# A change to a kernel

A Trainium2 kernel in Tile for eight cores. Each change is traced through the code before it is run; then its result is given, and at the end why.

## The inputs

From the reference program:

~~~python
D_MODEL = 2048
BATCH = 1
SEQ = 512
DEPTH = 1
CONV_WIDTH = D_MODEL // 2
ATTN_WIDTH = D_MODEL - CONV_WIDTH
DIFF_HEAD_DIM = 64
V_HEAD_DIM = 2 * DIFF_HEAD_DIM
N_DIFF_HEADS = ATTN_WIDTH // V_HEAD_DIM
CONV_KERNEL = 31
D_FF = -(-8 * D_MODEL // (3 * 256)) * 256
IN_WIDTH = 2 * CONV_WIDTH + 3 * ATTN_WIDTH
Q_BLOCK = 128
EPS = 1e-6
LN_EPS = 1e-5
kernel_name = "hymba_conformer_conv_diff_attn_swiglu"
_first_inputs = setup_float32
_narrow_inputs = setup_float32
~~~

The reference program's inputs, by name, type and shape, before any split over the cores:

~~~text
x: bfloat16 [1, 512, 2048]
norm1_g: bfloat16 [1, 2048]
w_in: bfloat16 [1, 2048, 5120]
conv_w: bfloat16 [1, 31, 1024]
conv_b: bfloat16 [1, 1024]
conv_ln_g: bfloat16 [1, 1024]
conv_ln_b: bfloat16 [1, 1024]
lam_q1: bfloat16 [1, 64]
lam_k1: bfloat16 [1, 64]
lam_q2: bfloat16 [1, 64]
lam_k2: bfloat16 [1, 64]
subln_g: bfloat16 [1, 128]
w_out: bfloat16 [1, 2048, 2048]
norm2_g: bfloat16 [1, 2048]
w_gate: bfloat16 [1, 2048, 5632]
w_up: bfloat16 [1, 2048, 5632]
w_down: bfloat16 [1, 5632, 2048]
final_g: bfloat16 [2048]
~~~

## The kernel

This version passes the check below.

~~~python
import numpy as np
import ml_dtypes
import concourse.bass as bass
import concourse.tile as tile
from concourse import mybir
BF = mybir.dt.bfloat16
F32 = mybir.dt.float32
AF = mybir.ActivationFunctionType
OP = mybir.AluOpType
AX = mybir.AxisListType
MESH = ("core_a", "core_b", "hbm")
GROUPS = [list(range(8))]
EPS = 1e-6
LN_EPS = 1e-5
def input_shard_spec():
    return {
        "conv_w": (None, None, MESH),
        "conv_b": (None, MESH),
        "conv_ln_g": (None, MESH),
        "conv_ln_b": (None, MESH),
        "norm2_g": (None, MESH),
        "w_out": (None, None, MESH),
        "w_gate": (None, None, MESH),
        "w_up": (None, None, MESH),
        "w_down": (None, MESH, None),
    }
def _constants():
    p = np.arange(128)
    ident = np.eye(128, dtype=np.float32)
    mask = np.where(p[None, :] <= p[:, None], 0.0, -1e30).astype(np.float32)
    sel = np.zeros((128, 8, 128), np.float32)
    for r in range(8):
        for t in range(16):
            for g in range(8):
                sel[16 * r + t, g, 8 * t + g] = 1.0
    rep = np.zeros((128, 128), np.float32)
    for g in range(8):
        rep[g, g::8] = 1.0
    grp = (p[:, None] // 8 == p[None, :] // 8).astype(np.float32)
    selb = np.zeros((128, 4, 128), np.float32)
    for i in range(4):
        selb[i, i] = 1.0
        selb[4 + i, i] = 1.0
    small = np.concatenate([ident, mask, rep, selb.reshape(128, 512)], 1).astype(ml_dtypes.bfloat16)
    return small, sel.reshape(128, 1024).astype(ml_dtypes.bfloat16), grp
def kernel(tc, ins, outs):
    nc = tc.nc
    V, A, PE, PO, SP = nc.vector, nc.scalar, nc.tensor, nc.gpsimd, nc.sync
    out = outs[0]
    c_small, c_sel, c_grp = _constants()
    d_small = nc.inline_tensor(c_small, name="c_small")
    d_sel = nc.inline_tensor(c_sel, name="c_sel")
    d_grp = nc.inline_tensor(c_grp, name="c_grp")
    with (
        tc.sbuf_pool(name="w", bufs=1) as wp,
        tc.sbuf_pool(name="o1", bufs=1) as o1,
        tc.sbuf_pool(name="o2", bufs=1) as o2,
        tc.sbuf_pool(name="o3", bufs=1) as o3,
        tc.sbuf_pool(name="o4", bufs=1) as o4,
        tc.sbuf_pool(name="o5", bufs=1) as o5,
        tc.sbuf_pool(name="s", bufs=1) as sp,
        tc.sbuf_pool(name="r", bufs=2) as rp,
        tc.psum_pool(name="acc", bufs=4) as pacc,
        tc.psum_pool(name="tp", bufs=2) as ptp,
        tc.psum_pool(name="sc", bufs=2) as psc,
    ):
        pid = SP.partition_id()
        pidv = V.partition_id()
        w_in = o2.tile([128, 16, 5, 128], BF, name="w_in", offset=0)
        w_out = wp.tile([128, 16, 256], BF, name="w_out")
        w_g = wp.tile([128, 16, 2, 704], BF, name="w_g")
        w_m = wp.tile([128, 16, 2, 64], BF, name="w_m")
        xt = o1.tile([128, 2, 2048], BF, name="xt", offset=0)
        xown = wp.tile([128, 4, 256], BF, name="xown")
        small = wp.tile([128, 3, 128], BF, name="small")
        selb = wp.tile([8, 4, 128], BF, name="selb")
        sel = wp.tile([128, 8, 128], BF, name="sel")
        grp = wp.tile([128, 128], F32, name="grp")
        vecs = wp.tile([6, 128], BF, name="vecs")
        vecw = wp.tile([31, 128], BF, name="vecw")
        vec1 = wp.tile([16, 128], BF, name="vec1")
        lamv = wp.tile([1, 4, 64], BF, name="lamv")
        fg8 = wp.tile([8, 256], BF, name="fg8")
        ident, maskt, rep = small[:, 0, :], small[:, 1, :], small[:, 2, :]
        x = ins["x"]
        win_v = ins["w_in"][0, :, :].rearrange("(t p) (j c) -> p t j c", p=128, j=5)
        A.dma_start(out=small[:, 0, :], in_=d_small[:, 0:128])
        A.dma_start(out=vec1[:], in_=ins["norm1_g"][:, :].flatten().rearrange("(a b) -> a b", b=128))
        A.dma_start(out=xt[:, 1, :], in_=x[0, 128:256, :])
        A.dma_start(out=vecw[:], in_=ins["conv_w"][0, :, :])
        for t in range(1):
            for c in range(2):
                SP.dma_start(out=xt[:, t, 1024 * c:1024 * c + 1024], in_=x[0, t * 128:(t + 1) * 128, 1024 * c:1024 * c + 1024])
        row = 0
        for nm, n, eng in (("norm2_g", 2, PO), ("conv_b", 1, PO), ("conv_ln_g", 1, PO), ("conv_ln_b", 1, PO), ("subln_g", 1, PO)):
            eng.dma_start(out=vecs[row:row + n, :], in_=ins[nm][:, :].flatten().rearrange("(a b) -> a b", b=128))
            row += n
        PO.dma_start(out=selb[:].rearrange("p a b -> p (a b)"), in_=d_small[0:8, 384:896])
        PO.dma_start(out=small[:, 1:3, :].rearrange("p a b -> p (a b)"), in_=d_small[:, 128:384])
        def load_in(js, n):
            for k in range(0, 16, n):
                for j in range(js.start, js.stop):
                    SP.dma_start(out=w_in[:, k:k + n, j, :], in_=win_v[:, k:k + n, j, bass.ds(pid * 128, 128)])
        xown_v = x[0, :, :].rearrange("(t p) c -> p t c", p=128)
        SP.dma_start(out=xown[:, 2:4, :], in_=xown_v[:, 2:4, bass.ds(pid * 256, 256)])
        load_in(slice(0, 2), 4)
        load_in(slice(2, 4), 4)
        for i, nm in enumerate(("lam_q1", "lam_k1", "lam_q2", "lam_k2")):
            SP.dma_start(out=lamv[:, i, :], in_=ins[nm][:, :])
        load_in(slice(4, 5), 4)
        def load_late():
            PO.memset(w_out[0:1, 0, 0:2], 0.0)
            SP.dma_start(out=w_out[:], in_=ins["w_out"][0, :, :].rearrange("(t p) c -> p t c", p=128))
            SP.dma_start(out=xown[:, 0:2, :], in_=xown_v[:, 0:2, bass.ds(pid * 256, 256)])
            SP.dma_start(out=fg8[:], in_=ins["final_g"][:].rearrange("(a b) -> a b", b=256))
            SP.dma_start(out=sel[:].rearrange("p a b -> p (a b)"), in_=d_sel[:, :])
            SP.dma_start(out=grp[:], in_=d_grp[:, :])
        def load_gu(q, js, gate=True):
            for j in js:
                nm = ("w_gate", "w_up")[j]
                if gate:
                    PO.memset(w_g[0:1, 4 * q, j, 0:2], 0.0)
                SP.dma_start(out=w_g[:, 4 * q:4 * q + 4, j, :],
                             in_=ins[nm][0, 512 * q:512 * q + 512, :].rearrange("(t p) c -> p t c", p=128))
        xT = o1.tile([128, 16, 256], BF, name="xT", offset=16384)
        xTb = o1.tile([128, 8, 2, 256], BF, name="xTb", offset=24576)
        xTv = [xT[:], xTb[:].rearrange("p a b c -> p (a b) c")]
        xTo = sp.tile([128, 2, 256], BF, name="xTo")
        ss_src = sp.tile([128, 2], F32, name="ss_src")
        ss_dst = sp.tile([128, 8, 2], F32, name="ss_dst")
        g1o = sp.tile([128, 2], F32, name="g1o")
        junko = sp.tile([128, 256], BF, name="junko")
        junk = o3.tile([128, 2048], BF, name="junk", offset=0)
        ssx = sp.tile([128, 4], F32, name="ssx")
        rsx = sp.tile([128, 4], F32, name="rsx")
        sv = sp.tile([128, 53], F32, name="sv")
        g1, g2, conv_b, ln_g, ln_b, subg, cw = (sv[:, 0:16], sv[:, 16:18], sv[:, 18:19], sv[:, 19:20],
                                                sv[:, 20:21], sv[:, 21:22], sv[:, 22:53])
        cwh = sp.tile([128, 31], F32, name="cwh")
        lnh = sp.tile([128, 2], F32, name="lnh")
        sub8 = sp.tile([128, 1], F32, name="sub8")
        diag = sp.tile([128, 31, 128], BF, name="diag")
        ones = sp.tile([128, 128], BF, name="ones")
        lams = sp.tile([128, 2], F32, name="lams")
        nlam = sp.tile([128, 1], F32, name="nlam")
        fg = sp.tile([128, 256], F32, name="fg")
        hpad = sp.tile([128, 542], BF, name="hpad")
        qT = sp.tile([128, 512], BF, name="qT")
        kT = sp.tile([128, 512], BF, name="kT")
        vt = sp.tile([128, 4, 128], BF, name="vt")
        H = range(2)
        mixT = [[o4.tile([128, 8, 256], BF, name=f"mixT{h}{i}", offset=8192 * h + 4096 * i) for i in range(2)] for h in H]
        hT = [o5.tile([128, 8, 2, 256], BF, name=f"hT{h}", offset=8192 * h) for h in H]
        st_src = [sp.tile([128, 4], F32, name=f"st_src{h}") for h in H]
        st_dst = [sp.tile([128, 8, 4], F32, name=f"st_dst{h}") for h in H]
        xs_src = [sp.tile([128, 2], F32, name=f"xs_src{h}") for h in H]
        xs_dst = [sp.tile([128, 8, 2], F32, name=f"xs_dst{h}") for h in H]
        avg = sp.tile([128, 2], BF, name="avg")
        mconv = [sp.tile([128, 256], BF, name=f"mconv{h}") for h in H]
        mattn = [sp.tile([128, 256], BF, name="mattn")] * 2
        hown = [sp.tile([128, 2, 256], BF, name=f"hown{h}") for h in H]
        fin_src = {}
        V.memset(ones[:], 1.0)
        V.memset(avg[:, 0:1], 1.0 / 1024)
        V.memset(avg[:, 1:2], 1.0 / 2048)
        V.memset(hpad[:, 0:30], 0.0)
        nhalf = sp.tile([128, 4], F32, name="nhalf")
        V.memset(nhalf[:], -0.5)
        def pw(o, i):
            PO.tensor_tensor(out=o, in0=i, in1=nhalf[:, 0:i.shape[1]], op=OP.pow)
        hl = sp.tile([128, 8], BF, name="hl")
        hlx = sp.tile([128, 8], BF, name="hlx")
        V.memset(hlx[:], 0.0)
        def tpf(name):
            return ptp.tile([128, 512], F32, name=name, tag="tp")
        def acc(name):
            return pacc.tile([128, 512], F32, name=name, tag="acc")
        def tps():
            return ptp.tile([128, 1024], BF, name="tpb", tag="tp")
        def scb(name):
            return psc.tile([128, 512], F32, name=name, tag="sc")
        def prep_g1():
            p = tps()
            PE.transpose(p[:, 0:16], vec1[:], ident[0:16, 0:16])
            V.tensor_copy(out=sv[:, 0:16], in_=p[:, 0:16])
        def prep_cw():
            p = tps()
            PE.transpose(p[:, 0:31], vecw[:], ident[0:31, 0:31])
            V.tensor_copy(out=sv[:, 22:53], in_=p[:, 0:31])
            V.tensor_scalar(out=cwh[:], in0=cw, scalar1=0.5, scalar2=None, op0=OP.mult)
        def prep_vec():
            p = tps()
            PE.transpose(p[:, 0:6], vecs[:], ident[0:6, 0:6])
            V.tensor_copy(out=sv[:, 16:22], in_=p[:, 0:6])
            V.tensor_scalar(out=lnh[:], in0=sv[:, 19:21], scalar1=0.5, scalar2=None, op0=OP.mult)
            V.tensor_scalar(out=sub8[:], in0=subg, scalar1=0.8, scalar2=None, op0=OP.mult)
        def prep_lam():
            pl = tpf("pl")
            PE.matmul(pl[:, 0:256], lhsT=ones[0:1, :], rhs=lamv[:].rearrange("p a b -> p (a b)"), start=True, stop=True)
            lsb = rp.tile([128, 4, 64], F32, name="lsb", tag="f32", bufs=6)
            V.tensor_copy(out=lsb[:].rearrange("p a b -> p (a b)"), in_=pl[:, 0:256])
            lamt = rp.tile([128, 4, 64], F32, name="lamt", tag="f32", bufs=6)[:, 0:2, :]
            for i in range(2):
                V.tensor_tensor(out=lamt[:, i, :], in0=lsb[:, 2 * i, :], in1=lsb[:, 2 * i + 1, :], op=OP.mult)
            V.reduce_sum(out=lams[:], in_=lamt, axis=AX.X)
            le = rp.tile([128, 2], F32, name="le")
            A.activation(out=le[:], in_=lams[:], func=AF.Exp)
            V.tensor_tensor(out=nlam[:], in0=le[:, 1:2], in1=le[:, 0:1], op=OP.subtract)
            V.tensor_scalar(out=nlam[:], in0=nlam[:], scalar1=-0.2, scalar2=None, op0=OP.add)
        def prep_fg():
            pf = tpf("pf")
            PE.matmul(pf[:, 0:256], lhsT=rep[0:8, :], rhs=fg8[:], start=True, stop=True)
            A.copy(out=fg[:], in_=pf[:, 0:256])
        def prep_diag(js, eng):
            for j in js:
                eng.tensor_scalar(out=diag[:, j, :], in0=ident, scalar1=cw[:, j:j + 1], scalar2=0.5, op0=OP.mult, op1=OP.mult)
        def hilo(v, n, hl):
            V.tensor_copy(out=hl[:, 0:n], in_=v)
            V.tensor_tensor(out=hl[:, 4:4 + n], in0=v, in1=hl[:, 0:n], op=OP.subtract)
        def hl_row(hl):
            p = tps()
            PE.transpose(p[0:8, 0:128], hl[:], ident)
            row = rp.tile([8, 128], BF, name="row")
            A.copy(out=row[:], in_=p[0:8, 0:128])
            return row
        def bcast(ps, row, n):
            for i in range(n):
                PE.matmul(ps[:, 128 * i:128 * i + 128], lhsT=selb[:, i, :], rhs=row[:], start=True, stop=True)
        def norm_x(t):
            A.activation(out=junk[:], in_=xt[:, t, :], func=AF.Square, accum_out=ssx[:, t:t + 1])
        def rs_x(h):
            v = rsx[:, 2 * h:2 * h + 2]
            if h == 1:
                V.reduce_sum(out=ssx[:, 2:4], in_=ss_dst[:].rearrange("p r f -> p f r"), axis=AX.X)
            V.tensor_scalar(out=v, in0=ssx[:, 2 * h:2 * h + 2], scalar1=1.0 / 2048, scalar2=EPS, op0=OP.mult, op1=OP.add)
            pw(v, v)
        def rs_xb(h):
            rs_xhl(h)
            rs_xrow()
        def rs_xhl(h):
            hilo(rsx[:, 2 * h:2 * h + 2], 2, hlx)
        def rs_xrow():
            lst["x"] = hl_row(hlx)
        def rs_x2(h):
            ps = tpf("prx")
            bcast(ps, lst["x"], 2)
            A.copy(out=rsb[:, 256 * h:256 * h + 256], in_=ps[:, 0:256])
        def xpose(t, hf):
            xpose_cp(t, hf, xpose_pe(t, hf))
        def xpose_pe(t, hf):
            p = pacc.tile([128, 1024], BF, name="xp", tag="acc")
            pv = p[:].rearrange("p (k t) -> p k t", k=8)
            for i in range(8):
                kt = 8 * hf + i
                PE.transpose(pv[:, i, :], xt[:, t, 128 * kt:128 * kt + 128], ident)
            return pv
        def xpose_cp(t, hf, pv):
            ks = slice(8 * hf, 8 * hf + 8)
            V.tensor_tensor(out=xT[:, ks, 128 * t:128 * t + 128], in0=pv,
                            in1=g1[:, ks].unsqueeze(2).to_broadcast([128, 8, 128]), op=OP.mult)
        def own_x():
            p = tps()
            for t in range(2):
                for ct in range(2):
                    PE.transpose(p[:, 256 * ct + 128 * t:256 * ct + 128 * t + 128], xown[:, 2 + t, 128 * ct:128 * ct + 128], ident)
            V.tensor_copy(out=g1o[:], in_=sv[:, bass.ds(pidv * 2, 2)])
            for ct in range(2):
                V.tensor_scalar(out=xTo[:, ct, :], in0=p[:, 256 * ct:256 * ct + 256], scalar1=g1o[:, ct:ct + 1], scalar2=None, op0=OP.mult)
            for t in range(2):
                A.activation(out=junko[:], in_=xown[:, 2 + t, :], func=AF.Square, accum_out=ss_src[:, t:t + 1])
        def own_send(cc, sem):
            inc = cc.remote_dma_broadcast_einops(xTb[:].rearrange("p a b c -> p a (b c)"), xTo[:].rearrange("p b c -> p (b c)"),
                                                 remote_sem=sem, repeat="R p f -> S p R f")
            inc += cc.remote_dma_broadcast_einops(ss_dst[:], ss_src[:], remote_sem=sem, repeat="R p f -> S p R f")
            cc.wait_inc(sem, inc, acquire=[xTb[:], ss_dst[:]])
        def in_mm(h, kt, js):
            for j in js:
                if j < 4:
                    bank, o = inp[h][j // 2], 256 * (j % 2)
                    PE.matmul(bank[:, o:o + 256], lhsT=w_in[:, kt, j, :], rhs=xTv[h][:, kt, :],
                              start=kt == 0 and j % 2 == 0, stop=kt == 15, skip_group_check=True)
                else:
                    for t in range(2):
                        ts = slice(128 * t, 128 * t + 128)
                        PE.matmul(inp[h][2][:, 128 * t:128 * t + 128], lhsT=xTv[h][:, kt, ts], rhs=w_in[:, kt, 4, :],
                                  start=kt == 0 and t == 0, stop=kt == 15, skip_group_check=True)
        def fin_ag(h):
            p = inp[h][0]
            hs = slice(256 * h, 256 * h + 256)
            gs = rp.tile([128, 256], F32, name="gs", tag="f32", bufs=6)
            V.tensor_tensor(out=gs[:], in0=p[:, 256:512], in1=rsb[:, hs], op=OP.mult)
            th = rp.tile([128, 256], F32, name="th", tag="f32", bufs=6)
            A.activation(out=th[:], in_=gs[:], func=AF.Tanh, scale=0.5)
            ar = rp.tile([128, 256], F32, name="ar", tag="f32", bufs=6)
            V.tensor_tensor(out=ar[:], in0=p[:, 0:256], in1=rsb[:, hs], op=OP.mult)
            V.scalar_tensor_tensor(out=hpad[:, 30 + 256 * h:286 + 256 * h], in0=th[:], scalar=1.0, in1=ar[:],
                                   op0=OP.add, op1=OP.mult)
        def fin_qk(h):
            hs = slice(256 * h, 256 * h + 256)
            for j, dst in enumerate((qT, kT)):
                V.tensor_tensor(out=dst[:, hs], in0=inp[h][1][:, 256 * j:256 * j + 256], in1=rsb[:, hs], op=OP.mult)
        def fin_v(h):
            for t in range(2):
                g = 2 * h + t
                A.activation(out=vt[:, g, :], in_=inp[h][2][:, 128 * t:128 * t + 128], func=AF.Copy, scale=rsx[:, g:g + 1])
        inp = {}
        cst = {}
        lst = {}
        NPE = (31, 21)
        side = {}
        def conv_dve(h, lo, hi):
            if lo == NPE[h]:
                side[h] = rp.tile([128, 256], F32, name="cd", bufs=1)
            cd = side[h]
            for j in range(lo, hi):
                src = hpad[:, j + 256 * h:j + 256 * h + 256]
                if j == NPE[h]:
                    V.tensor_scalar(out=cd[:], in0=src, scalar1=cwh[:, j:j + 1], scalar2=conv_b, op0=OP.mult, op1=OP.add)
                else:
                    V.scalar_tensor_tensor(out=cd[:], in0=src, scalar=cwh[:, j:j + 1], in1=cd[:], op0=OP.mult, op1=OP.add)
        def conv(h, lo, hi):
            if lo == 0:
                cst[h] = acc("pc")
            pc = cst[h]
            for j in range(lo, hi):
                PE.matmul(pc[:, 0:256], lhsT=diag[:, j, :], rhs=hpad[:, j + 256 * h:j + 256 * h + 256],
                          start=j == 0, stop=j == NPE[h] - 1)
        def conv_evac(h):
            pc = cst[h]
            c32 = rp.tile([128, 256], F32, name="c32", tag="f32", bufs=6)
            c16 = [rp.tile([128, 256], BF, name=f"c16{i}", bufs=1) for i in range(2)]
            if h in side:
                V.tensor_tensor(out=c32[:], in0=side[h][:], in1=pc[:, 0:256], op=OP.add)
                A.activation(out=c16[1][:], in_=c32[:], func=AF.Square)
                A.copy(out=c16[0][:], in_=c32[:])
            else:
                A.activation(out=c16[1][:], in_=pc[:, 0:256], func=AF.Square, bias=conv_b)
                A.activation(out=c16[0][:], in_=pc[:, 0:256], func=AF.Identity, bias=conv_b)
                A.activation(out=c32[:], in_=pc[:, 0:256], func=AF.Identity, bias=conv_b)
            cst[h] = (c32, c16, pc)
        def conv_stats(h, cc, sem):
            c32, c16, pc = cst[h]
            ps = tpf("pst")
            for i in range(2):
                for t in range(2):
                    PE.matmul(ps[:, 2 * i + t:2 * i + t + 1], lhsT=c16[i][:, 128 * t:128 * t + 128], rhs=avg[:, 0:1], start=True, stop=True)
            V.tensor_copy(out=st_src[h][:], in_=ps[:, 0:4])
            inc = cc.remote_dma_broadcast_einops(st_dst[h][:], st_src[h][:], remote_sem=sem, repeat="R p f -> S p R f")
            cc.wait_inc(sem, inc, acquire=[st_dst[h][:]])
        def conv_ln_a(h):
            tk = rp.tile([128, 4], F32, name="tk")
            m2 = rp.tile([128, 2], F32, name="m2")
            V.reduce_sum(out=tk[:], in_=st_dst[h][:].rearrange("p r f -> p f r"), axis=AX.X)
            V.tensor_tensor(out=m2[:], in0=tk[:, 0:2], in1=tk[:, 0:2], op=OP.mult)
            V.tensor_tensor(out=m2[:], in0=tk[:, 2:4], in1=m2[:], op=OP.subtract)
            V.tensor_scalar(out=m2[:], in0=m2[:], scalar1=0.0, scalar2=LN_EPS, op0=OP.max, op1=OP.add)
            pw(tk[:, 2:4], m2[:])
            lst[h] = tk
        def conv_ln_b(h):
            tk = lst[h]
            V.scalar_tensor_tensor(out=tk[:, 0:2], in0=tk[:, 0:2], scalar=-1.0, in1=tk[:, 2:4], op0=OP.mult, op1=OP.mult)
            hilo(tk[:], 4, hl)
        def conv_ln_t(h):
            lst["row"] = hl_row(hl)
        def conv_ln_c(h):
            c32, c16, pc = cst[h]
            ps = tpf("pst3")
            bcast(ps, lst["row"], 4)
            d = rp.tile([128, 256], F32, name="d", tag="f32", bufs=6)
            V.tensor_tensor(out=d[:], in0=ps[:, 256:512], in1=c32[:], op=OP.mult)
            V.tensor_tensor(out=d[:], in0=ps[:, 0:256], in1=d[:], op=OP.add)
            V.tensor_scalar(out=d[:], in0=d[:], scalar1=lnh[:, 0:1], scalar2=lnh[:, 1:2], op0=OP.mult, op1=OP.add)
            lst[h] = d
        def conv_ln_d(h, cc, sem):
            d = lst[h]
            t2 = rp.tile([128, 256], F32, name="t2", tag="f32", bufs=6)
            A.activation(out=t2[:], in_=d[:], func=AF.Tanh)
            V.scalar_tensor_tensor(out=mconv[h][:], in0=t2[:], scalar=1.0, in1=d[:], op0=OP.add, op1=OP.mult)
            inc = cc.remote_dma_broadcast_einops(mixT[h][0][:], mconv[h][:], remote_sem=sem, repeat="R p f -> S p R f")
            cc.wait_inc(sem, inc, acquire=[mixT[h][0][:]])
        ast = {}
        def scores(qt):
            scores_mm(qt)
            scores_sm(qt)
        def scores_mm(qt):
            n = 128 * (qt + 1)
            ps = [acc("s0"), acc("s1")] if qt != 2 else [scb("s0"), scb("s1")]
            for c in range(2):
                r = slice(64 * c, 64 * c + 64)
                PE.matmul(ps[c][:, 0:n], lhsT=qT[r, 128 * qt:128 * qt + 128], rhs=kT[r, 0:n], start=True, stop=False)
            for c in range(2):
                PE.matmul(ps[c][:, n - 128:n], lhsT=ident, rhs=maskt, start=False, stop=True)
            ast[qt] = ps
        def scores_sm(qt):
            ps = ast[qt]
            n = 128 * (qt + 1)
            mx = rp.tile([128, 2], F32, name="mx")
            pr = rp.tile([128, 2, 512], BF, name="pr")
            ssum = rp.tile([128, 2], F32, name="ssum")
            rc = rp.tile([128, 2], F32, name="rc")
            for c in range(2):
                V.reduce_max(out=mx[:, c:c + 1], in_=ps[c][:, 0:n], axis=AX.X)
            V.tensor_scalar(out=mx[:], in0=mx[:], scalar1=-0.125, scalar2=None, op0=OP.mult)
            for c in range(2):
                A.activation(out=pr[:, c, 0:n], in_=ps[c][:, 0:n], func=AF.Exp, bias=mx[:, c:c + 1], scale=0.125,
                             accum_out=ssum[:, c:c + 1])
            ast[qt] = (pr, rc, ssum)
        def probs(qt):
            n = 128 * (qt + 1)
            pr, rc, ssum = ast[qt]
            dgp = rp.tile([128, 128], BF, name="dgp")
            V.reciprocal(out=rc[:], in_=ssum[:])
            V.scalar_tensor_tensor(out=rc[:, 1:2], in0=rc[:, 1:2], scalar=ssum[:, 0:1], in1=nlam[:], op0=OP.mult, op1=OP.mult)
            V.tensor_scalar(out=dgp[:], in0=ident, scalar1=rc[:, 1:2], scalar2=None, op0=OP.mult)
            ast[qt] = (pr, rc, dgp)
        def pT(qt):
            pr, rc, dgp = ast[qt]
            n = qt + 1
            p = tpf("paT")
            for b in range(n):
                bs = slice(128 * b, 128 * b + 128)
                PE.matmul(p[:, bs], lhsT=pr[:, 0, bs], rhs=ident, start=True, stop=False)
                PE.matmul(p[:, bs], lhsT=pr[:, 1, bs], rhs=dgp[:], start=False, stop=True)
            aT = rp.tile([128, 4, 128], BF, name="aT")
            A.copy(out=aT[:, 0:n, :].rearrange("p a b -> p (a b)"), in_=p[:, 0:128 * n])
            ast[qt] = (aT, rc)
        def pv(qt):
            aT, rc = ast[qt]
            n = qt + 1
            if qt % 2 == 0:
                ast["po"] = scb("po")
            po = ast["po"][:, 128 * (qt % 2):128 * (qt % 2) + 128]
            for b in range(n):
                PE.matmul(po, lhsT=aT[:, b, :], rhs=vt[:, b, :], start=b == 0, stop=b == n - 1)
            if qt % 2 == 0:
                ast["so"] = rp.tile([128, 2], F32, name="so")
            so = ast["so"][:, qt % 2:qt % 2 + 1]
            jo = rp.tile([128, 128], BF, name="jo")
            on = rp.tile([128, 128], BF, name="on")
            A.activation(out=jo[:], in_=po, func=AF.Square, scale=rc[:, 0:1], accum_out=so)
            ast[qt] = (po, so, on, rc)
        def pv_rs(h):
            so = ast["so"]
            V.tensor_scalar(out=so[:], in0=so[:], scalar1=1.0 / 128, scalar2=EPS, op0=OP.mult, op1=OP.add)
            pw(so[:], so[:])
        def pvn(qt):
            po, so, on, rc = ast[qt]
            V.tensor_scalar(out=on[:], in0=po, scalar1=so, scalar2=rc[:, 0:1], op0=OP.mult, op1=OP.mult)
            ast[qt] = on
        def oT(qt):
            p = tps()
            PE.transpose(p[:, 0:128], ast[qt][:], ident)
            h, q = qt // 2, qt % 2
            V.tensor_scalar(out=mattn[h][:, 128 * q:128 * q + 128], in0=p[:, 0:128], scalar1=sub8[:], scalar2=None, op0=OP.mult)
        def attn_send(h, cc, sem):
            inc = cc.remote_dma_broadcast_einops(mixT[h][1][:], mattn[h][:], remote_sem=sem, repeat="R p f -> S p R f")
            cc.wait_inc(sem, inc, acquire=[mixT[h][1][:]])
        rst = {}
        xst = {}
        def out_proj(h, part, first):
            if first:
                rst[h] = [acc("pout"), acc("pout")]
            for ct in range(2):
                ps = rst[h][ct]
                if first:
                    for t in range(2):
                        PE.matmul(ps[:, 128 * t:128 * t + 128], lhsT=xown[:, 2 * h + t, 128 * ct:128 * ct + 128], rhs=ident,
                                  start=t == 0, stop=False, skip_group_check=True)
                for kt in range(8 * part, 8 * part + 8):
                    PE.matmul(ps[:, 0:256], lhsT=w_out[:, kt, 128 * ct:128 * ct + 128], rhs=mixT[h][part][:, kt - 8 * part, :],
                              start=False, stop=not first and kt % 8 == 7, skip_group_check=True)
        def x2_evac(h):
            pss = rst[h]
            x2 = rp.tile([128, 2, 256], BF, name="x2", bufs=1)
            sq = rp.tile([128, 2, 256], BF, name="sq", bufs=1)
            V.tensor_scalar(out=hown[h][:, 0, :], in0=pss[0][:, 0:256], scalar1=g2[:, 0:1], scalar2=None, op0=OP.mult)
            A.activation(out=hown[h][:, 1, :], in_=pss[1][:, 0:256], func=AF.Copy, scale=g2[:, 1:2])
            for ct in range(2):
                A.activation(out=sq[:, ct, :], in_=pss[ct][:, 0:256], func=AF.Square)
            for ct in range(2):
                V.tensor_copy(out=x2[:, ct, :], in_=pss[ct][:, 0:256])
            xst[h] = (x2, sq)
        def x2_send(h, cc, sem):
            xst["inc"] = cc.remote_dma_broadcast_einops(hT[h][:].rearrange("p a b c -> p a (b c)"),
                                                 hown[h][:].rearrange("p b c -> p (b c)"),
                                                 remote_sem=sem, repeat="R p f -> S p R f")
        def x2_stats(h, cc, sem):
            x2, sq = xst[h]
            inc = xst["inc"]
            ps = tpf("pxs")
            for t in range(2):
                for ct in range(2):
                    PE.matmul(ps[:, t:t + 1], lhsT=sq[:, ct, 128 * t:128 * t + 128], rhs=avg[:, 1:2], start=ct == 0, stop=ct == 1)
            A.copy(out=xs_src[h][:], in_=ps[:, 0:2])
            inc += cc.remote_dma_broadcast_einops(xs_dst[h][:], xs_src[h][:], remote_sem=sem, repeat="R p f -> S p R f")
            cc.wait_inc(sem, inc, acquire=[hT[h][:], xs_dst[h][:]])
        def x2_tok(h):
            x2, sq = xst[h]
            p = tps()
            for t in range(2):
                for ct in range(2):
                    PE.transpose(p[:, 256 * t + 128 * ct:256 * t + 128 * ct + 128], x2[:, ct, 128 * t:128 * t + 128], ident)
            V.tensor_copy(out=x2tok[:, 2 * h:2 * h + 2, :].rearrange("p a b -> p (a b)"), in_=p[:, 0:512])
        def x2_rs(h):
            tk = rp.tile([128, 2], F32, name="tkx")
            V.reduce_sum(out=tk[:], in_=xs_dst[h][:].rearrange("p r f -> p f r"), axis=AX.X)
            V.tensor_scalar(out=tk[:], in0=tk[:], scalar1=EPS, scalar2=None, op0=OP.add)
            pw(tk[:], tk[:])
            rst[h] = tk
        def x2_rs_b(h):
            x2_rs_hl(h)
            x2_rs_row()
        def x2_rs_hl(h):
            hilo(rst[h][:], 2, hlx)
        def x2_rs_row():
            xst["row"] = hl_row(hlx)
        def x2_rs_c(h):
            row = xst["row"]
            ps = tpf("pxr2")
            bcast(ps, row, 2)
            rs = rp.tile([128, 256], F32, name="rs")
            A.copy(out=rs[:], in_=ps[:, 0:256])
            rst[h] = rs
        gst = {}
        def gu(h, c):
            gu_mm(h, c)
            gu_ev(h, c)
        def gu_mm(h, c, js=H, ks=range(16)):
            hv = hT[h][:].rearrange("p a b c -> p (a b) c")
            if 0 in js and 0 in ks:
                gst[h, c] = acc("pgu")
            ps = gst[h, c]
            if c < 5:
                for j in js:
                    for kt in range(16):
                        PE.matmul(ps[:, 256 * j:256 * j + 256], lhsT=w_g[:, kt, j, 128 * c:128 * c + 128], rhs=hv[:, kt, :],
                                  start=kt == 0, stop=kt == 15)
            else:
                for kt in ks:
                    PE.matmul(ps[:, 0:256], lhsT=w_m[:, kt, :, :].rearrange("p a b -> p (a b)"), rhs=hv[:, kt, :], start=kt == 0, stop=kt == 15)
        def gu_t(t, c):
            h, o = t // 2, 128 * (t % 2)
            hv = hT[h][:].rearrange("p a b c -> p (a b) c")
            ps = acc("pgt")
            for j in range(2):
                for kt in range(16):
                    PE.matmul(ps[:, 128 * j:128 * j + 128], lhsT=w_g[:, kt, j, 128 * c:128 * c + 128], rhs=hv[:, kt, o:o + 128],
                              start=kt == 0, stop=kt == 15)
            rsl = rst[h][:, o:o + 128]
            gp, tg, up = (rp.tile([128, 256], F32, name=nm, tag="f32", bufs=6)[:, 0:128] for nm in ("gp", "tg", "up"))
            V.tensor_tensor(out=gp, in0=ps[:, 0:128], in1=rsl, op=OP.mult)
            A.activation(out=tg, in_=gp, func=AF.Tanh, scale=0.5)
            V.scalar_tensor_tensor(out=up, in0=ps[:, 128:256], scalar=0.5, in1=rsl, op0=OP.mult, op1=OP.mult)
            V.scalar_tensor_tensor(out=gp, in0=tg, scalar=1.0, in1=gp, op0=OP.add, op1=OP.mult)
            V.tensor_tensor(out=act[:, c, 128 * t:128 * t + 128], in0=gp, in1=up, op=OP.mult)
        def gu_ev(h, c):
            rs = rst[h]
            hs = slice(256 * h, 256 * h + 256)
            ps = gst[h, c]
            if c < 5:
                n, gsl, usl = 128, ps[:, 0:256], ps[:, 256:512]
                rsl = rs[:]
            else:
                n, gsl, usl = 64, ps[0:64, 0:256], ps[64:128, 0:256]
                rsl = rs[64:128, :]
            gp = rp.tile([128, 256], F32, name="gp", tag="f32", bufs=6)
            tg = rp.tile([128, 256], F32, name="tg", tag="f32", bufs=6)
            up = rp.tile([128, 256], F32, name="up", tag="f32", bufs=6)
            V.tensor_tensor(out=gp[0:n, :], in0=gsl, in1=rs[0:n, :], op=OP.mult)
            A.activation(out=tg[0:n, :], in_=gp[0:n, :], func=AF.Tanh, scale=0.5)
            if c < 5:
                V.scalar_tensor_tensor(out=up[:], in0=usl, scalar=0.5, in1=rsl, op0=OP.mult, op1=OP.mult)
            else:
                up2 = rp.tile([128, 256], F32, name="up2", bufs=1)
                V.scalar_tensor_tensor(out=up2[64:128, :], in0=usl, scalar=0.5, in1=rsl, op0=OP.mult, op1=OP.mult)
                A.copy(out=up[0:64, :], in_=up2[64:128, :])
            V.scalar_tensor_tensor(out=gp[0:n, :], in0=tg[0:n, :], scalar=1.0, in1=gp[0:n, :], op0=OP.add, op1=OP.mult)
            PO.tensor_tensor(out=act[0:n, c, hs], in0=gp[0:n, :], in1=up[0:n, :], op=OP.mult)
            if c == 5:
                A.copy(out=act[64:128, c, hs], in_=act[0:64, c, hs])
        def down(t, a, mid=None):
            ts = slice(128 * t, 128 * t + 128)
            pss = [acc("pd"), acc("pd")]
            last5 = t == 0 and a == 0
            def five():
                for b in range(2):
                    PE.matmul(pss[b][:], lhsT=act[64 * b:64 * b + 64, 5, ts], rhs=w_d5[64 * b:64 * b + 64, a, :],
                              start=not last5, stop=last5)
            if not last5:
                five()
            order = [(b, kt) for b in range(2) for kt in range(5)]
            if a == 0:
                order = [(b, kt) for b in range(2) for kt in range(4)] + [(0, 4), (1, 4)]
            for b, kt in order:
                q = 2 * a + b
                PE.matmul(pss[b][:], lhsT=act[:, kt, ts], rhs=w_d[:, kt, 512 * q:512 * q + 512],
                          start=last5 and kt == 0, stop=not last5 and kt == 4)
            if last5:
                five()
            for b in range(2):
                q = 2 * a + b
                o = part[t][:, 512 * q:512 * q + 512]
                if t == 3:
                    V.tensor_tensor(out=o, in0=pss[b][:], in1=zpad[:, 512 * q:512 * q + 512], op=OP.add)
                elif b == 0:
                    A.copy(out=o, in_=pss[b][:])
                else:
                    V.tensor_copy(out=o, in_=pss[b][:])
                if mid is not None and b == 0:
                    mid()
            if t < 3 and a == 1:
                dst = part[t][:, bass.ds(pidv * 256, 256)]
                V.tensor_tensor(out=dst, in0=dst, in1=x2tok[:, t, :], op=OP.add)
        def rs_send(t, cc, sem):
            inc = cc.remote_dma_broadcast_einops(rec[t][:], part[t][:], remote_sem=sem, rearrange="R (S t) (g c) -> S (t g) R c",
                                                 sizes=dict(g=8))
            cc.wait_inc(sem, inc, acquire=[rec[t][:]])
        NG = (6, 2)
        def rs_part(a, cc, sem):
            inc = cc.remote_dma_broadcast_einops(rech[a][:], part[3][:, 1536 * a:1536 * a + 256 * NG[a]], remote_sem=sem,
                                                 rearrange="R (S t) c -> S (R t) c")
            cc.wait_inc(sem, inc, acquire=[rech[a][:]])
        fst = {}
        def fin_tot(t):
            tot = rp.tile([128, 256], F32, name="tot")
            fst[t] = tot
            return tot
        def fin_sum(t, hs=H):
            tot = fst[t] if t in fst else fin_tot(t)
            for h in hs:
                cs = slice(128 * h, 128 * h + 128)
                V.reduce_sum(out=tot[:, cs], in_=rec[t][:, :, cs].rearrange("p r c -> p c r"), axis=AX.X)
        def fin_part(a):
            if a == 0:
                fst[3] = scb("pfin")
            for g in range(NG[a]):
                PE.matmul(fst[3][:, 0:256], lhsT=sel[:, 6 * a + g, :], rhs=rech[a][:, 256 * g:256 * g + 256],
                          start=a == 0 and g == 0, stop=a == 1 and g == 1)
        def fin_norm(t):
            fs = rp.tile([128, 1], F32, name="fs")
            fr = rp.tile([128, 1], F32, name="fr")
            fj = rp.tile([128, 256], BF, name="fj")
            src = fst[t][:, 0:256]
            A.activation(out=fj[:], in_=src, func=AF.Square, accum_out=fs[:])
            fst[t] = (src, fs, fr)
        def fin_scale(t):
            src, fs, fr = fst[t]
            p2 = scb("pfs")
            PE.matmul(p2[:, 0:1], lhsT=grp[:], rhs=fs[:], start=True, stop=True)
            V.tensor_scalar(out=fr[:], in0=p2[:, 0:1], scalar1=1.0 / 2048, scalar2=EPS, op0=OP.mult, op1=OP.add)
            pw(fr[:], fr[:])
            fin_src[t] = rp.tile([128, 256], BF, name="fin_src")
            V.scalar_tensor_tensor(out=fin_src[t][:], in0=src, scalar=fr[:], in1=fg[:], op0=OP.mult, op1=OP.mult)
        def fin_send(ts, cc, sem):
            inc = 0
            for t in ts:
                inc += cc.remote_dma_broadcast_einops(fin[t][:], fin_src[t][:], remote_sem=sem, repeat="R p f -> S p R f")
            cc.wait_inc(sem, inc, acquire=[fin[t][:] for t in ts])
            for t in ts:
                SP.dma_start(out=out[0, 128 * t:128 * t + 128, :].rearrange("(r t) (g c) -> (t g) r c", r=8, g=8), in_=fin[t][:])
        E = mybir.EngineType
        with tc.manual_schedule(engines={E.PE, E.DVE, E.Activation, E.Pool}):
            outs1 = [b[:] for h in H for b in (*mixT[h], hT[h], st_dst[h], xs_dst[h])] + [xTb[:], ss_dst[:]]
            with tc.collective(replica_groups=GROUPS, shared_outs=outs1, sems=9) as cc:
                S = cc.sems
                def dummies(n):
                    w = tpf("warm")
                    for _ in range(n):
                        PE.matmul(w[:, 0:128], lhsT=ones[:], rhs=ones[:], start=True, stop=True)
                dummies(24)
                xp = [xpose_pe(0, 0)]
                prep_g1()
                xp.append(xpose_pe(0, 1))
                xpose_cp(0, 0, xp[0])
                xpose_cp(0, 1, xp[1])
                prep_cw()
                norm_x(0)
                dummies(12)
                xpose(1, 0)
                xpose(1, 1)
                norm_x(1)
                dummies(16)
                rsb = o3.tile([128, 512], F32, name="rsb", offset=4096)
                inp1 = [scb("pvA"), acc("pagA"), acc("pqkA")]
                inp[0] = (inp1[1], inp1[2], inp1[0])
                ga, qk, vv = (0, 1), (2, 3), (4,)
                prep_diag(range(4), PO)
                rs_x(0)
                prep_diag(range(4, 16), PO)
                prep_diag(range(16, 20), V)
                for kt in range(16):
                    in_mm(0, kt, ga)
                    if kt == 9:
                        rs_xb(0)
                        prep_diag(range(20, 24), V)
                    if kt == 13:
                        rs_x2(0)
                        prep_vec()
                fin_ag(0)
                prep_diag(range(24, 31), V)
                for kt in range(6):
                    in_mm(0, kt, qk)
                conv(0, 0, 16)
                own_x()
                conv(0, 16, 20)
                prep_lam()
                conv(0, 20, 31)
                conv_evac(0)
                for kt in range(6, 10):
                    in_mm(0, kt, qk)
                conv_stats(0, cc, S[0])
                own_send(cc, S[8])
                load_late()
                inp1 = [scb("pagB"), None, None]
                inp[1] = inp1
                for kt in range(10, 16):
                    in_mm(0, kt, qk)
                conv_ln_a(0)
                fin_qk(0)
                for kt in range(7):
                    in_mm(0, kt, vv)
                scores_mm(0)
                scores_mm(1)
                scores_sm(0)
                conv_ln_b(0)
                for kt in range(7, 10):
                    in_mm(0, kt, vv)
                scores_sm(1)
                conv_ln_t(0)
                for kt in range(10, 16):
                    in_mm(0, kt, vv)
                probs(0)
                rs_x(1)
                for kt in range(2):
                    in_mm(1, kt, ga)
                pT(0)
                fin_v(0)
                probs(1)
                for kt in range(2, 4):
                    in_mm(1, kt, ga)
                pT(1)
                conv_ln_c(0)
                load_gu(0, [0])
                for kt in range(4, 6):
                    in_mm(1, kt, ga)
                pv(0)
                pv(1)
                rs_xhl(1)
                pv_rs(0)
                conv_ln_d(0, cc, S[1])
                for kt in range(6, 10):
                    in_mm(1, kt, ga)
                rs_xrow()
                for kt in range(10, 14):
                    in_mm(1, kt, ga)
                pvn(0)
                pvn(1)
                oT(0)
                oT(1)
                attn_send(0, cc, S[2])
                for q in range(1, 4):
                    load_gu(q, [0])
                for kt in range(14, 16):
                    in_mm(1, kt, ga)
                rs_x2(1)
                inp1[1] = acc("pqkB")
                fin_ag(1)
                conv_dve(1, 21, 25)
                for kt in range(5):
                    in_mm(1, kt, qk)
                out_proj(0, 0, True)
                out_proj(0, 1, False)
                x2_evac(0)
                x2_send(0, cc, S[3])
                for kt in range(5, 14):
                    in_mm(1, kt, qk)
                conv_dve(1, 25, 31)
                x2_stats(0, cc, S[3])
                for q in range(4):
                    load_gu(q, [1])
                for kt in range(14, 16):
                    in_mm(1, kt, (2, 3))
                fin_qk(1)
                inp1[2] = scb("pvB")
                for kt in range(16):
                    in_mm(1, kt, (4,))
                fin_v(1)
                act = o3.tile([128, 6, 512], BF, name="act", offset=0)
                x2tok = o3.tile([128, 4, 256], BF, name="x2tok", offset=6144)
                part = [o2.tile([128, 2048], BF, name=f"part{t}", offset=4096 * t) for t in range(4)]
                zpad = o2.tile([128, 2048], BF, name="zpad", offset=16384)
                w_d = o1.tile([128, 5, 2048], BF, name="w_d", offset=0)
                w_d5 = o1.tile([128, 2, 512], BF, name="w_d5", offset=20480)
                conv(1, 0, 6)
                x2_rs(0)
                scores(2)
                x2_rs_hl(0)
                conv(1, 6, 11)
                scores(3)
                conv(1, 11, 14)
                prep_fg()
                x2_rs_row()
                probs(2)
                conv(1, 14, 21)
                conv_evac(1)
                probs(3)
                gu_mm(0, 0, [0])
                x2_rs_c(0)
                pT(2)
                conv_stats(1, cc, S[4])
                gu_mm(0, 0, [1])
                pT(3)
                pv(2)
                conv_ln_a(1)
                gu_ev(0, 0)
                gu_mm(0, 1, [0])
                pv(3)
                conv_ln_b(1)
                pv_rs(1)
                conv_ln_t(1)
                gu_mm(0, 1, [1])
                conv_ln_c(1)
                pvn(2)
                pvn(3)
                gu_mm(0, 2, [0])
                oT(2)
                oT(3)
                attn_send(1, cc, S[6])
                conv_ln_d(1, cc, S[5])
                gu_ev(0, 1)
                gu_mm(0, 2, [1])
                PO.memset(w_d[0:1, 0:5, 0:2], 0.0)
                PO.memset(w_d5[0:1, 0, 0:2], 0.0)
                PO.memset(w_d5[64:65, 0, 0:2], 0.0)
                SP.dma_start(out=w_d[:, 0:3, :], in_=ins["w_down"][0, 0:384, :].rearrange("(t p) c -> p t c", p=128))
                SP.dma_start(out=w_d[:, 3:5, :], in_=ins["w_down"][0, 384:640, :].rearrange("(t p) c -> p t c", p=128))
                wd5 = ins["w_down"][0, 640:704, :].rearrange("p (a b c) -> b p a c", a=2, b=2)
                for b in range(2):
                    SP.dma_start(out=w_d5[64 * b:64 * b + 64, :, :], in_=wd5[b])
                x2_tok(0)
                V.memset(zpad[:], 0.0)
                gu_ev(0, 2)
                gu(0, 3)
                out_proj(1, 0, True)
                out_proj(1, 1, False)
                x2_evac(1)
                x2_send(1, cc, S[7])
                for q in range(4):
                    for j in range(2):
                        PO.tensor_copy(out=w_m[:, 4 * q:4 * q + 4, j, :], in_=w_g[:, 4 * q:4 * q + 4, j, 640:704])
                gu_mm(0, 4, [0])
                x2_stats(1, cc, S[7])
                x2_tok(1)
                gu_mm(0, 4, [1])
                x2_rs(1)
                gu_ev(0, 4)
                gu_mm(0, 5)
                x2_rs_hl(1)
                gu_mm(1, 5, ks=range(8))
                x2_rs_row()
                gu_ev(0, 5)
                V.tensor_copy(out=zpad[:, bass.ds(pidv * 256, 256)], in_=x2tok[:, 3, :])
            rec = [o4.tile([128, 8, 256], BF, name=f"rec{t}", offset=4096 * t) for t in range(3)]
            rech = [o4.tile([128, 256 * NG[a]], BF, name=f"rech{a}", offset=12288 + 3072 * a) for a in range(2)]
            fin = [o1.tile([128, 8, 256], BF, name=f"fin{t}", offset=24576 + 4096 * t) for t in range(2)]
            fin += [o5.tile([128, 8, 256], BF, name=f"fin{t}", offset=4096 * (t - 2)) for t in range(2, 4)]
            outs2 = [b[:] for b in rec + rech + fin]
            with tc.collective(replica_groups=GROUPS, shared_outs=outs2, sems=8) as cc:
                S = cc.sems
                gu_mm(1, 5, ks=range(8, 16))
                x2_rs_c(1)
                gu_ev(1, 5)
                down(0, 0)
                down(0, 1)
                rs_send(0, cc, S[0])
                down(1, 0)
                down(1, 1)
                rs_send(1, cc, S[1])
                fin_sum(0)
                fin_norm(0)
                gu(1, 0)
                fin_scale(0)
                gu_t(2, 1)
                fin_sum(1)
                fin_norm(1)
                gu_t(2, 2)
                gu_t(2, 3)
                fin_scale(1)
                fin_send([0, 1], cc, S[5])
                gu_t(2, 4)
                down(2, 0)
                down(2, 1)
                rs_send(2, cc, S[2])
                gu_t(3, 1)
                fin_sum(2)
                fin_norm(2)
                gu_t(3, 2)
                gu_t(3, 3)
                fin_scale(2)
                fin_send([2], cc, S[6])
                gu_t(3, 4)
                down(3, 0)
                down(3, 1, lambda: rs_part(0, cc, S[3]))
                rs_part(1, cc, S[4])
                fin_part(0)
                fin_part(1)
                fin_norm(3)
                fin_scale(3)
                fin_send([3], cc, S[7])
~~~

## The check

Each version is built for the chip and then run in the instruction-level simulator with its race detector on. The run must end, and the outputs must be finite and agree with the reference within bounds. A version can fail by a data race, a semaphore race, a deadlock, NaN or inf, wrong values, a read of memory that it has not written, or a refusal by the build. The simulator fills memory that was never written with NaN and refuses most reads of bytes that still belong to an earlier tile. Tile gives a tile its slot at its first write; tiles of one tag take their slots in the order in which the code first writes them, while other ready work may be reordered; a deadlock over slots is found when the kernel is built.

## Change 1, to the kernel above

~~~diff
--- before.py
+++ after.py
@@ -36,7 +36,7 @@
     rep = np.zeros((128, 128), np.float32)
     for g in range(8):
         rep[g, g::8] = 1.0
-    grp = (p[:, None] // 8 == p[None, :] // 8).astype(np.float32)
+    grp = (p[:, None] // 8 == p[None, :] // 8).astype(np.float32) / 2048
     selb = np.zeros((128, 4, 128), np.float32)
     for i in range(4):
         selb[i, i] = 1.0
@@ -112,6 +112,8 @@
             PO.memset(w_out[0:1, 0, 0:2], 0.0)
             SP.dma_start(out=w_out[:], in_=ins["w_out"][0, :, :].rearrange("(t p) c -> p t c", p=128))
             SP.dma_start(out=xown[:, 0:2, :], in_=xown_v[:, 0:2, bass.ds(pid * 256, 256)])
+            load_gu(0, [0], False)
+            load_gu(1, [0], False)
             SP.dma_start(out=fg8[:], in_=ins["final_g"][:].rearrange("(a b) -> a b", b=256))
             SP.dma_start(out=sel[:].rearrange("p a b -> p (a b)"), in_=d_sel[:, :])
             SP.dma_start(out=grp[:], in_=d_grp[:, :])
@@ -306,7 +308,7 @@
         inp = {}
         cst = {}
         lst = {}
-        NPE = (31, 21)
+        NPE = (31, 18)
         side = {}
         def conv_dve(h, lo, hi):
             if lo == NPE[h]:
@@ -638,26 +640,50 @@
                           start=a == 0 and g == 0, stop=a == 1 and g == 1)
         def fin_norm(t):
             fs = rp.tile([128, 1], F32, name="fs")
-            fr = rp.tile([128, 1], F32, name="fr")
             fj = rp.tile([128, 256], BF, name="fj")
             src = fst[t][:, 0:256]
             A.activation(out=fj[:], in_=src, func=AF.Square, accum_out=fs[:])
-            fst[t] = (src, fs, fr)
-        def fin_scale(t):
-            src, fs, fr = fst[t]
+            fst[t] = (src, fs)
+        def fin_rs(t):
+            src, fs = fst[t]
+            fr = rp.tile([128, 1], F32, name="fr")
             p2 = scb("pfs")
             PE.matmul(p2[:, 0:1], lhsT=grp[:], rhs=fs[:], start=True, stop=True)
-            V.tensor_scalar(out=fr[:], in0=p2[:, 0:1], scalar1=1.0 / 2048, scalar2=EPS, op0=OP.mult, op1=OP.add)
+            V.tensor_scalar(out=fr[:], in0=p2[:, 0:1], scalar1=EPS, scalar2=None, op0=OP.add)
             pw(fr[:], fr[:])
+            return fr
+        def fin_scale(t):
+            src, fs = fst[t]
+            fr = fin_rs(t)
             fin_src[t] = rp.tile([128, 256], BF, name="fin_src")
             V.scalar_tensor_tensor(out=fin_src[t][:], in0=src, scalar=fr[:], in1=fg[:], op0=OP.mult, op1=OP.mult)
+        def fin_out(t, a, b):
+            SP.dma_start(out=out[0, 128 * t:128 * t + 128, :].rearrange("(r t) (g c) -> (t g) r c", r=8, g=8)[:, a:b, :],
+                         in_=fin[t][:, a:b, :])
         def fin_send(ts, cc, sem):
             inc = 0
             for t in ts:
                 inc += cc.remote_dma_broadcast_einops(fin[t][:], fin_src[t][:], remote_sem=sem, repeat="R p f -> S p R f")
             cc.wait_inc(sem, inc, acquire=[fin[t][:] for t in ts])
             for t in ts:
-                SP.dma_start(out=out[0, 128 * t:128 * t + 128, :].rearrange("(r t) (g c) -> (t g) r c", r=8, g=8), in_=fin[t][:])
+                fin_out(t, 0, 8)
+        def fin_late(t, cc, sy, sr):
+            src = fst[t][:, 0:256]
+            y = rp.tile([128, 256], BF, name="fin_src")
+            V.tensor_tensor(out=y[:], in0=src, in1=fg[:], op=OP.mult)
+            inc = cc.remote_dma_broadcast_einops(yall[:], y[:], remote_sem=sy, repeat="R p f -> S p R f")
+            cc.wait_inc(sy, inc, acquire=[yall[:]])
+            fin_norm(t)
+            fr = fin_rs(t)
+            inc = cc.remote_dma_broadcast_einops(frall[:], fr[:], remote_sem=sr, repeat="R p f -> S p R f")
+            cc.wait_inc(sr, inc, acquire=[frall[:]])
+            for h in range(2):
+                for r in range(4 * h, 4 * h + 4):
+                    if r % 4 == 3:
+                        A.activation(out=fin[t][:, r, :], in_=yall[:, r, :], func=AF.Copy, scale=frall[:, r, :])
+                    else:
+                        V.tensor_scalar(out=fin[t][:, r, :], in0=yall[:, r, :], scalar1=frall[:, r, :], scalar2=None, op0=OP.mult)
+                fin_out(t, 4 * h, 4 * h + 4)
         E = mybir.EngineType
         with tc.manual_schedule(engines={E.PE, E.DVE, E.Activation, E.Pool}):
             outs1 = [b[:] for h in H for b in (*mixT[h], hT[h], st_dst[h], xs_dst[h])] + [xTb[:], ss_dst[:]]
@@ -740,7 +766,6 @@
                     in_mm(1, kt, ga)
                 pT(1)
                 conv_ln_c(0)
-                load_gu(0, [0])
                 for kt in range(4, 6):
                     in_mm(1, kt, ga)
                 pv(0)
@@ -758,14 +783,14 @@
                 oT(0)
                 oT(1)
                 attn_send(0, cc, S[2])
-                for q in range(1, 4):
+                for q in range(2, 4):
                     load_gu(q, [0])
                 for kt in range(14, 16):
                     in_mm(1, kt, ga)
                 rs_x2(1)
                 inp1[1] = acc("pqkB")
                 fin_ag(1)
-                conv_dve(1, 21, 25)
+                conv_dve(1, 18, 25)
                 for kt in range(5):
                     in_mm(1, kt, qk)
                 out_proj(0, 0, True)
@@ -801,7 +826,7 @@
                 prep_fg()
                 x2_rs_row()
                 probs(2)
-                conv(1, 14, 21)
+                conv(1, 14, 18)
                 conv_evac(1)
                 probs(3)
                 gu_mm(0, 0, [0])
@@ -864,8 +889,10 @@
             rech = [o4.tile([128, 256 * NG[a]], BF, name=f"rech{a}", offset=12288 + 3072 * a) for a in range(2)]
             fin = [o1.tile([128, 8, 256], BF, name=f"fin{t}", offset=24576 + 4096 * t) for t in range(2)]
             fin += [o5.tile([128, 8, 256], BF, name=f"fin{t}", offset=4096 * (t - 2)) for t in range(2, 4)]
-            outs2 = [b[:] for b in rec + rech + fin]
-            with tc.collective(replica_groups=GROUPS, shared_outs=outs2, sems=8) as cc:
+            yall = o5.tile([128, 8, 256], BF, name="yall", offset=8192)
+            frall = sp.tile([128, 8, 1], F32, name="frall")
+            outs2 = [b[:] for b in rec + rech + fin[0:3] + [yall, frall]]
+            with tc.collective(replica_groups=GROUPS, shared_outs=outs2, sems=9) as cc:
                 S = cc.sems
                 gu_mm(1, 5, ks=range(8, 16))
                 x2_rs_c(1)
@@ -904,6 +931,4 @@
                 rs_part(1, cc, S[4])
                 fin_part(0)
                 fin_part(1)
-                fin_norm(3)
-                fin_scale(3)
-                fin_send([3], cc, S[7])
+                fin_late(3, cc, S[7], S[8])
~~~

### Trace

1. The diff, in order.
 - `grp` is divided by 2048.
 - `load_late` gains `load_gu(0, [0], False)` and `load_gu(1, [0], False)`, ungated. Their later gated calls go: `load_gu(0, [0])` is removed and the loop becomes `range(2, 4)`.
 - `NPE = (31, 18)`, with `conv_dve(1, 18, 25)` and `conv(1, 14, 18)`.
 - `fin_norm` loses `fr`; `fin_rs` creates it, with bank tag "sc"; `fin_out` holds the output DMA.
 - `fin_late` is new: `yall`, `frall`, semaphores S[7] and S[8], tag "fin_src".
 - `yall` is at `o5` offset 8192 and `frall` is in `sp`. `outs2` drops `fin[3]` and gains both; `sems=9`.
 - The tail calls `fin_late(3, ...)`.

2. Does the scaling move break the norm? `grp` stays float32 and 1/2048 is an exact power of two. `p2` then holds the mean square over the eight lanes of a token, and `fin_rs` adds EPS once before `pw`. It was `p2/2048 + EPS` before. The value is the same for t = 0..3.

3. Are the early gate loads safe? `w_g` is in a `bufs=1` pool and no other tile shares its bytes. q=0 covers `w_g[:, 0:4, 0, :]`, q=1 covers 4:8, and the later loop covers 8:12 and 12:16. The j=1 half is still loaded for q = 0..3. Every kt of both halves is written before `gu_mm(0, 0, [0])`. The removed memsets only held the DMA back and carried no data. Closed.

4. Does the convolution cover 31 taps once? For h=1 the PE runs 0:6, 6:11, 11:14 and 14:18. It starts at j=0 and stops at j=17, which equals `NPE[1] - 1`. DVE runs 18..24, then 25..30. At lo=18 `lo == NPE[h]` creates `cd`, and j=18 takes the `tensor_scalar` that writes it with `conv_b`. The first source is `hpad[:, 274:530]` and the last, j=30, is `hpad[:, 286:542]`. `fin_ag(1)` has written 286:542 and `fin_ag(0)` 30:286. The sum is complete.

5. Do the pool rotations hold? "fin_src" has two slots: t=0, 1, 2, then `y`. `y` takes the slot of t=1, whose send was under S[5]. "sc" has two banks: `pfin` holds one and `pfs` for t=3 the other. "fr" is first written after "fs", once per t. No cycle appears.

6. Are the new operands legal? `y` reads one PSUM input and one SBUF input on VectorE, and the Trainium skill's PSUM page allows one PSUM tensor input. `frall[:, r, :]` is [128, 1] float32, a pointer scalar. The ScalarE `Copy` with a pointer scale has the form of `fin_v`. `y` and `fin_norm` both read the `pfin` bank from two engines; Tile serialises a same-bank pair. r runs 0..7: 3 and 7 go to ScalarE, the rest to VectorE, so `fin[3]` is fully written before its two halves go out.

7. Is `fin[3]` free to be local? It lies at `o5` 4096..8192, inside `hT[0]` (0..8192). The last reader of `hT[0]` is `gu_mm(0, 5)`, in the first collective. Closed. `frall` adds 32 bytes per partition, so no space sum is needed.

8. Who owns the bytes of `yall`? `yall` is [128, 8, 256] BF, 4096 bytes, at 8192..12288 of `o5`. `hT[1]` is `offset=8192 * h` with 8·2·256·2 = 8192 bytes, so 8192..16384. The overlap is its first half, kt 0..7. `hT[1]` is read inside the second collective: by `gu(1, 0)` and by `gu_t` for t=2 and t=3, whose last call is `gu_t(3, 4)`. Every one of these reads kt 0..7.

9. Does data flow order the remote write after those reads? A peer sends `y` after its `fin_part(1)`, which needs S[4], filled by every core's `rs_part(1)`. That follows `down(3, 1)`, which consumes `act` from `gu_t(3, 4)`. By value, no peer's `y` can land before the reads end, so a plain data race is not the natural result.

10. What about the claim on the buffer? `yall` stands in `shared_outs=outs2`, given at the opening of the collective. Peers may write a shared output without any local instruction, so a collective has ready signals that peers wait for. A ready signal that covers `yall` must follow the release of `hT[1]`, and that release depends on all its accessors, `gu_t(3, 4)` included.

11. Can `gu_t(3, 4)` run before the signal? PE follows the written order under `manual_schedule`. `fin_scale(0)` comes before `gu_t(2, 1)` and does `PE.matmul(p2[:, 0:1], lhsT=grp[:], rhs=fs[:], ...)`. `fs` needs `fin_sum(0)`, which reads `rec[0]`, which needs S[0] from `rs_send(0)` of all eight cores. Those sends wait for the ready signals. The chain reads: ready signal, `hT[1]` release, `gu_t(3, 4)`, `fin_scale(0)` matmul, `rec[0]`, peers' sends, ready signal. It closes on itself.

12. Was any earlier shared output in this position? `rec` and `rech` lie over `mixT`, last read by `out_proj(1, 1, False)`. `fin[0]` and `fin[1]` lie over `xTb`, last read by `in_mm(1, 15, (4,))`. `fin[2]` and the old `fin[3]` lie over `hT[0]`. All those readers come before the second collective opens. `yall` is the only shared output over a tile still read inside its own collective. The lines of the collective's entry are not printed, so whether one signal covers all outputs is not shown; a signal per buffer or per send would break the chain, by step 9.

13. Weighing. Arithmetic, taps, weight loads, rotations and operands close. The one place that stays open is `yall` over the live `hT[1]`: with the claim at the opening of the collective, the release waits on PE work that itself waits on the collective. The forecast is a cycle found while building, with a pass as the main alternative if the claim is only made at `acquire=[yall[:]]`.

Verdict before the run: it deadlocks (chance of passing: 32 in 100).

### Result

The version deadlocked.

~~~text
concourse.bass_interp.DeadlockException: Deadlock detected!
Tile yall_1406 (needed by I-1408, InstRemoteDMABroadcastHostgenTriggerAnt from kernel.py::895) is waiting for a slot of tag 'offset=8192 bytes=4096 bufs=1 align_bytes=32' of pool 'o5' (bufs=1); live tiles on the bytes of that tag's free slots: hT1_212.
Tile pd_1485 (needed by I-1487, InstMatmult from kernel.py::589) is waiting for a slot of tag 'acc' of pool 'acc' (bufs=4); all of that tag's slots are held by pd_1434, pd_1450, pd_1469, pd_1470.
If the tiles on a line above must be live at the same time, raise bufs= for their tag or give some of them another tag.
If tiles on the same bytes must be live at the same time, give one of them other bytes, for example with offset= or a larger ring window.
Core 0, ins I-1409, InstRegisterAlu from kernel.py::895 deadlocked waiting for instruction I-1408, InstRemoteDMABroadcastHostgenTriggerAnt from kernel.py::895 to start in instruction I-1409
Core 0, ins I-1432, InstTensorTensor from kernel.py::580 deadlocked waiting for instruction I-1409, InstRegisterAlu from kernel.py::895 to start in instruction I-1432
Core 0, ins I-1433, InstTensorCopy from kernel.py::582 deadlocked waiting for instruction I-1432, InstTensorTensor from kernel.py::580 to complete in instruction I-1433
Core 0, ins I-1448, InstTensorCopy from kernel.py::608 deadlocked waiting for instruction I-1433, InstTensorCopy from kernel.py::582 to start in instruction I-1448
Core 0, ins I-1464, InstTensorCopy from kernel.py::608 deadlocked waiting for instruction I-1448, InstTensorCopy from kernel.py::608 to start in instruction I-1464
Core 0, ins I-1466, InstTensorTensor from kernel.py::615 deadlocked waiting for instruction I-1448, InstTensorCopy from kernel.py::608 to complete in instruction I-1466
Core 0, ins I-1466, InstTensorTensor from kernel.py::615 deadlocked waiting for instruction I-1464, InstTensorCopy from kernel.py::608 to complete in instruction I-1466
[cut]
~~~

## Trying a fix

Steps 8, 10 and 13 found it: I-1408 needs `yall_1406` at offset 8192 while `hT1_212` lives. On Pool, I-1409 and I-1432 queue behind it; `down` stalls, leaving `pd_1485` unplaced. `yall` needs bytes free at the opening: 4096..8192, over `hT[0]`. Local `fin[3]` can take 8192.

~~~diff
--- before.py
+++ after.py
@@ -889,6 +889,6 @@
             rech = [o4.tile([128, 256 * NG[a]], BF, name=f"rech{a}", offset=12288 + 3072 * a) for a in range(2)]
             fin = [o1.tile([128, 8, 256], BF, name=f"fin{t}", offset=24576 + 4096 * t) for t in range(2)]
-            fin += [o5.tile([128, 8, 256], BF, name=f"fin{t}", offset=4096 * (t - 2)) for t in range(2, 4)]
-            yall = o5.tile([128, 8, 256], BF, name="yall", offset=8192)
+            fin += [o5.tile([128, 8, 256], BF, name=f"fin{t}", offset=8192 * (t - 2)) for t in range(2, 4)]
+            yall = o5.tile([128, 8, 256], BF, name="yall", offset=4096)
             frall = sp.tile([128, 8, 1], F32, name="frall")
             outs2 = [b[:] for b in rec + rech + fin[0:3] + [yall, frall]]
~~~

`yall` now overlaps only `hT[0]`, whose last reader `gu_mm(0, 5)` precedes the second collective. `fin[2]` keeps 0..4096. `fin[3]` is first written after `gu_t(3, 4)`, so its wait for `hT[1]` closes no cycle, and the space total is unchanged. What remains is a fault the deadlock hid: the four-byte-per-partition send of `fr`, the split output, or the extra bfloat16 rounding of `y`. These look sound, so a pass is favoured. Chance of passing: 86 in 100.

The patched version passed the check.

The run confirms the build and the simulated check with the two swapped offsets. It settles the doubts about `fr`'s four-byte send, the split output and `y`'s extra rounding only within the check's bounds; the patched version was not run on a chip. The patch cures the fault by moving the claimed bytes off `hT[1]`, and gives up nothing of the change. Only the local `fin[3]` now waits for the readers of `hT[1]`, and by step 9 its data already come after them. The printed code shows no other shared output needing a move.

## Why change 1 failed

A shared output needs its bytes when the collective opens, so the last reader of the tile beneath it must not wait, directly or through queue order, on anything that the opening holds back: here the Pool instructions behind its trigger, or the peers' sends. The rule comes from Tile's slot claim for `shared_outs`. Before the change, `fin[2]` and `fin[3]` lay over `hT[0]`, whose readers precede the second collective; nothing shared lay over `hT[1]`.

On a chip. The build stops while the instructions are being ordered, so no program exists and nothing reaches a chip.

The trace in hindsight. The forecast of the change was right; steps 8 and 10 decided it. Step 11 gives a route that is not the reported one: "`gu_t(3, 4)`, `fin_scale(0)` matmul, `rec[0]`, peers' sends". The reported cycle stays on core 0 and passes through `gu_ev(1, 5)`, the `down` copies and the full "acc" banks, so PE stops in `down(1, 1)`, ahead of `gu(1, 0)` and `fin_scale(0)` in the written order. Step 8's list of the reads of `hT[1]` inside the second collective is incomplete: `gu_mm(1, 5, ks=range(8, 16))` reads kt 8..15 there, outside the bytes of `yall`.

Step 12's open doubt, "whether one signal covers all outputs is not shown", rests on unprinted lines. The message settles the part that matters: a trigger at the opening needs `yall`'s slot. The reported cycle needs no peer, so step 12 is wrong that a signal per buffer would be enough to break it: one that waits in Pool's queue at the opening still holds back `gu_ev(1, 5)`. That also removes step 13's alternative of a claim made only at `acquire=[yall[:]]`. The patched version passed with the arithmetic, taps, loads and rotations of steps 2 to 6 unchanged.

To carry over. When a change adds a tile to the `shared_outs` of a collective, list the tiles on its bytes and their last readers: a reader inside that same collective holds a slot that the opening already waits for, and the two deadlock when that reader in turn waits on what the opening holds back.
